# A change to a kernel

A Trainium2 kernel in Tile. Each change is traced through the code before it is run; then its result is given, and at the end why.

## The inputs

From the reference program:

~~~python
D_MODEL = 1024
BATCH = 1
SEQ = 1024
DEPTH = 2
N_MIXERS = 4
GROUP_W = D_MODEL // N_MIXERS
HEAD_DIM = 64
N_HEADS = GROUP_W // HEAD_DIM
NORM_EPS = 1e-6
RWKV_W_RANK = 32
RWKV_A_RANK = 32
RWKV_G_RANK = 64
RWKV_GN_EPS = 64e-5
SB_BLOCK = 128
ML_CHUNK = 64
ML_CONV = 4
GATE_CAP = 15.0
DSA_BLOCK = 128
IDX_HEADS = 4
IDX_DIM = 32
TOPK_MAX = 256
ROPE_THETA = 10000.0
N_GROUPS = 4
EXP_PER_GROUP = 8
N_EXPERTS = N_GROUPS * EXP_PER_GROUP
EXPERT_FF = D_MODEL // 2
TOP_IN_GROUP = 2
MOE_BLOCK = 128
A_SIZES = (GROUP_W, GROUP_W, GROUP_W, RWKV_W_RANK, RWKV_A_RANK, RWKV_G_RANK)
B_SIZES = (GROUP_W, GROUP_W, GROUP_W)
C_SIZES = (GROUP_W, GROUP_W, GROUP_W, GROUP_W, N_HEADS, N_HEADS)
D_SIZES = (GROUP_W, HEAD_DIM, HEAD_DIM, IDX_HEADS * IDX_DIM, IDX_DIM, IDX_HEADS)
A_COLS = sum(A_SIZES)
B_COLS = sum(B_SIZES)
C_COLS = sum(C_SIZES)
D_COLS = sum(D_SIZES)
P_TOTAL = A_COLS + B_COLS + C_COLS + D_COLS
kernel_name = "hymba_style_rwkv7_stickbreak_mlstm_dsa_hmoe"
~~~

The reference program's inputs, by name, type and shape:

~~~text
x: float32 [1, 1024, 1024]
c: float32 [1, 1024]
ada_w: float32 [2, 1024, 6144]
ada_b: float32 [2, 6144]
norm1_g: float32 [2, 1024]
norm2_g: float32 [2, 1024]
w_in: float32 [2, 1024, 3244]
rk_mu: float32 [2, 896]
rk_w0: float32 [2, 256]
rk_w2: float32 [2, 32, 256]
rk_a0: float32 [2, 256]
rk_a2: float32 [2, 32, 256]
rk_g2: float32 [2, 64, 256]
rk_kk: float32 [2, 256]
rk_ka: float32 [2, 256]
rk_rk: float32 [2, 256]
rk_ln_g: float32 [2, 256]
rk_ln_b: float32 [2, 256]
sb_norm_g: float32 [2, 256]
ml_conv_w: float32 [2, 4, 512]
ml_conv_b: float32 [2, 512]
ml_ig_b: float32 [2, 4]
ml_fg_b: float32 [2, 4]
ml_norm_g: float32 [2, 256]
ds_qn_g: float32 [2, 64]
ds_kn_g: float32 [2, 64]
ds_out_g: float32 [2, 256]
w_out: float32 [2, 1024, 1024]
moe_wg: float32 [2, 1024, 4]
moe_bg: float32 [2, 4]
moe_we: float32 [2, 1024, 32]
moe_be: float32 [2, 32]
moe_w1: float32 [2, 32, 1024, 512]
moe_w3: float32 [2, 32, 1024, 512]
moe_w2: float32 [2, 32, 512, 1024]
~~~

## The kernel

This version passes the check below. Parts that the changes do not touch are left out, as marked.

~~~python
import math
from contextlib import ExitStack
import numpy as np
import concourse.bass as bass
import concourse.tile as tile
from concourse import mybir
from concourse._compat import with_exitstack
F32 = mybir.dt.float32
F32R = mybir.dt.float32r
BF16 = mybir.dt.bfloat16
I32 = mybir.dt.int32
U32 = mybir.dt.uint32
# ... lines 13 to 18 left out
P = 128
S = 1024
D = 1024
NT = 8
L_LAYERS = 2
SLOT = 1056
NEG = -1.0e30
A0, B0, C0, D0 = 0, 896, 1664, 2696
# ... lines 27 to 30 left out
PARAM_ROWS = [("mu", 7), ("w0", 2), ("a0", 2), ("kk", 2), ("ka", 2), ("rk", 2), ("lng", 2), ("lnb", 2),
              ("sbg", 2), ("cw", 16), ("cb", 4), ("mlg", 2), ("dsg", 2), ("n1", 8), ("n2", 8)]
PARAM_OFF = {}
_o = 0
for _n, _k in PARAM_ROWS:
    PARAM_OFF[_n] = _o
# ... lines 37 to 74 left out
class K:
    def __init__(self, ctx, tc, nbig, nmed, consts_dram):
        self.tc, self.nc, self.n = tc, tc.nc, 0
        self.ctx = ctx
        self.bigp = ctx.enter_context(tc.tile_pool(name="big", bufs=nbig))
        self.medp = ctx.enter_context(tc.tile_pool(name="med", bufs=nmed))
        self.cp = ctx.enter_context(tc.tile_pool(name="cp", bufs=1))
# ... lines 82 to 96 left out
    def big(self, name, cols=SLOT, dt=F32):
        t = self.bigp.tile([P, cols], dt, tag="big", name=self.uid(name))
        return t
    def small(self, name, cols, bufs=2, dt=F32, parts=P):
        if cols > 160:
            return self.medp.tile([parts, cols], dt, tag="med", name=self.uid(name))
        return self.sp.tile([parts, cols], dt, tag=f"s_{name}", name=self.uid(name), bufs=bufs)
    def med(self, name, cols=512, dt=F32):
        return self.small(name, cols, dt=dt)
    def psum(self, tag, cols=512):
        return self.ps.tile([P, cols], F32, tag=tag, name=self.uid(tag), bufs=PSB[tag])
# ... lines 108 to 116 left out
    def tr(self, out, in_):
        n, o = in_.shape[0], in_.base_partition()
        self.pe += n / 1200
        return self.nc.tensor.transpose(out, in_, self.c("ident")[o:o + n, o:o + n])
# ... lines 121 to 136 left out
        V = self.nc.vector
        n = x.shape[1]
        t = self.small(f"nw{n}", n, bufs=4)
        V.tensor_scalar(x, x, eps, None, op0=ALU.add)
        self.act(out, x, AF.Ln)
        self.act(out, out, AF.Exp, scale=-0.5)
        V.tensor_tensor(t, out, out, op=ALU.mult)
        V.tensor_tensor(t, t, x, op=ALU.mult)
        V.tensor_scalar(t, t, -0.5, 1.5, op0=ALU.mult, op1=ALU.add)
        V.tensor_tensor(out, out, t, op=ALU.mult)
# ... lines 147 to 158 left out
    live = [[0.0, total, g] for g, total in streams]
    while live:
        s = min(live, key=lambda x: x[0] / x[1])
        before = k.pe
# ... lines 163 to 171 left out
def drain(gens):
    gens = list(gens)
    while gens:
        for g in list(gens):
            try:
                next(g)
            except StopIteration:
                gens.remove(g)
# ... lines 180 to 184 left out
class Rwkv:
    def __init__(self, k, pc, lw, rst, tk, l):
        self.k, self.pc, self.lw, self.rst = k, pc, lw, rst
# ... lines 188 to 216 left out
    def prep(self, ct, hf):
        k, nc, pc = self.k, self.k.nc, self.pc
        V, G = nc.vector, nc.gpsimd
# ... lines 220 to 242 left out
        G.tensor_scalar(ks, a, pc("ka", ct), pc("oka", ct), op0=ALU.mult, op1=ALU.add)
        V.tensor_tensor(ks, ks, kr, op=ALU.mult)
# ... lines 245 to 247 left out
        mid, fx, e0 = f[:, 0:8], f[:, 8:16], f[:, 24:25]
        V.tensor_copy(mid, c3[:, :, 31])
        V.tensor_tensor(c3, c3, mid.unsqueeze(2).to_broadcast([P, 8, 64]), op=ALU.subtract)
# ... lines 251 to 270 left out
        V.tensor_tensor(kn, kn, a, op=ALU.mult)
        V.tensor_tensor(kn, kn, cs, op=ALU.mult)
# ... lines 273 to 275 left out
        V.tensor_tensor(ks, ks, cs, op=ALU.mult)
# ... lines 277 to 279 left out
        V.tensor_tensor(bon, pb, v, op=ALU.mult)
# ... lines 281 to 283 left out
    def unit(self, ct, hf, nb):
        k, nc, j = self.k, self.k.nc, self.job[ct, hf]
        V, G = nc.vector, nc.gpsimd
        ts = slice(128 * nb, 128 * nb + 128)
        ar, be, ka, v, y = j["ar"][:, nb], j["be"], j["ka"], j["v"], self.y[ct, hf]
        pt = k.psum("pj").rearrange("p (x c) -> p x c", x=4)
        for i, src in enumerate((ar[:, 0, :], be[:, ts], ka[:, ts], v[:, ts])):
# ... lines 291 to 362 left out
        for c, py in zip(ch, pys):
# ... lines 364 to 377 left out
        if nb == 0 and hf:
            s1 = k.small("st", 64, bufs=4)
            V.tensor_scalar(s1, s, j["e0"], None, op0=ALU.mult)
            s = s1
        py = k.psum("b", 128)
        for c in range(2):
# ... lines 384 to 390 left out
            s1 = k.small("st", 64, bufs=4)
# ... lines 392 to 405 left out
    def out(self, ct, hf, part):
        k, pc, j = self.k, self.pc, self.job[ct, hf]
        t = slice(256 * part, 256 * part + 256)
        y, V = self.y[ct, hf][:, t], k.nc.vector
# ... lines 410 to 422 left out
        V.tensor_tensor(y, sq, pg, op=ALU.mult)
        self.done.add((ct, hf, part))
        yield
    def run(self, width=3):
        self.job = {}
        jobs = [(ct, hf) for hf in range(2) for ct in range(2)]
        yield from self.prep(*jobs[0])
        units = [(ct, 0, nb) for ct in range(2) for nb in range(4)] + [(ct, 1, nb) for nb in range(4) for ct in range(2)]
        ahead = {(0, 0, 1): jobs[1], (1, 0, 0): jobs[2], (1, 0, 2): jobs[3]}
        live, side = [], []
        while units or live or side:
            while units and len(live) < width and units[0][:2] in self.job and "bon" in self.job[units[0][:2]]:
                u = units.pop(0)
                live.append((u, self.unit(*u)))
                if u in ahead:
                    side.append(self.prep(*ahead[u]))
            for it in list(live):
                try:
                    next(it[1])
                    yield
                except StopIteration:
                    live.remove(it)
                    if it[0][2] % 2:
                        side.append(self.out(*it[0][:2], it[0][2] // 2))
            for g in list(side):
                try:
                    next(g)
                    yield
                except StopIteration:
                    side.remove(g)
def head_norm(k, y, g, extra=None, eps=None):
    V = k.nc.vector
# ... lines 455 to 462 left out
    V.scalar_tensor_tensor(y, y, g, sq, op0=ALU.mult, op1=ALU.mult)
class Stick:
    def __init__(self, k, pc):
        self.k, self.pc = k, pc
        self.qk, self.y, self.done = {}, {}, set()
    def unit(self, i, h, py):
        k, nc = self.k, self.k.nc
        V, G = nc.vector, nc.gpsimd
# ... lines 471 to 485 left out
        G.tensor_tensor(e[:, dg], e[:, dg], k.c("sl"), op=ALU.mult)
# ... lines 487 to 490 left out
        G.tensor_tensor(z[:, dg], z[:, dg], k.c("sl"), op=ALU.mult)
        yield
        at = e
        for o in range(0, kl, 512):
            n = min(512, kl - o)
            pt = k.psum("a", n)
            for b in range(n // 128):
                k.tr(pt[:, 128 * b:128 * b + 128], z[:, o + 128 * b:o + 128 * b + 128])
# ... lines 499 to 503 left out
    def run(self, tk, l):
        k = self.k
        groups = [(f, ct) for f in range(2) for ct in range(2)]
        self.load(tk, l, *groups[0])
        for g, (f, ct) in enumerate(groups):
            if g > 1:
                self.load(tk, l, f, ct)
            n = 4 * f + 4
            self.v = k.big("sv", 128 * n).rearrange("p (n c) -> p n c", n=n)
            k.nc.sync.dma_start(self.v, tk.pk[l][0:128 * n, 128 * ct:128 * ct + 128].rearrange("(n p) c -> p n c", p=P))
            y = self.y[ct, f] = k.med("yb")
            for i in range(4 * f, 4 * f + 4):
                if i == 2 and g == 0:
                    self.load(tk, l, *groups[1])
                py = k.psum("t", 128)
                gens = [self.unit(i, 2 * ct + h, py) for h in range(2)]
                while gens:
                    for n in list(gens):
                        try:
                            next(n)
                            yield
                        except StopIteration:
                            gens.remove(n)
                k.ev(y[:, 128 * (i % 4):128 * (i % 4) + 128], py)
            head_norm(k, y, self.pc("sbg", ct), eps=self.eps)
            self.done.add((ct, f))
            yield
    def load(self, tk, l, f, ct):
        k = self.k
        rows = lambda j, h, x: tk.rows(l, "b", 4 * x + j)[64 * h:64 * h + 64]
        dma = lambda t, src: k.nc.sync.dma_start(t.bitcast(F32), src)
# ... lines 535 to 549 left out
class Mlstm:
    def __init__(self, k, pc, gb, idb, mneg4, tk, l):
        self.k, self.pc, self.gb = k, pc, gb
# ... lines 553 to 555 left out
        self.gt = k.small("gates", 64, bufs=1)
    def take_t(self, j, h, ps):
        k, nc = self.k, self.k.nc
        V, G = nc.vector, nc.gpsimd
        x, a = k.med("cx", 515), k.med("ca")
        if h == 0:
            G.memset(x[:, 0:3], 0.0)
        else:
            G.tensor_copy(x[:, 0:3], self.x[:, 512:515])
        self.x = x
        k.act(x[:, 3:515], ps)
        w = lambda i: self.pc("cw", 4 * i + j)
        G.tensor_scalar(a, x[:, 3:515], w(3), self.pc("cb", j), op0=ALU.mult, op1=ALU.add)
# ... lines 569 to 578 left out
    def gates(self):
        k, nc = self.k, self.k.nc
        V = nc.vector
# ... lines 582 to 587 left out
        k.tr(pg[0:32, 0:128], g[:, 0:32])
        k.tr(pg[0:32, 128:256], g[:, 32:64])
# ... lines 590 to 594 left out
        V.tensor_tensor_scan(ml, lf, li, initial=NEG, op0=ALU.add, op1=ALU.max)
        yield
        pe = k.psum("b", 128)
        k.tr(pe[0:1, 0:32], b[:, 127:128])
        k.tr(pe[0:1, 32:64], ml[:, 127:128])
# ... lines 600 to 609 left out
        pc = k.psum("b", 128)
        k.mm(pc[0:32, 0:1], row[:, 64:96], one[0:1, 0:1])
        k.mm(pc[0:32, 1:2], row[:, 160:192], one[0:1, 0:1])
        k.mm(pc[:, 2:34], one[0:1, 0:128], row[:, 128:160])
        col = k.small("col", 2, bufs=1, parts=32)
        V.tensor_copy(col, pc[0:32, 0:2])
        self.sold = k.small("sold", 16, bufs=1).rearrange("p (j c) -> p j c", j=2)
        for q in range(2):
            hs = slice(64 * q, 64 * q + 64)
            V.tensor_copy(self.sold[hs], pc[hs, 2:34].rearrange("p (c j q) -> p q j c", j=2, q=2)[:, q])
        yield
        V.scalar_tensor_tensor(m, b, col[:, 0:1], ml, op0=ALU.add, op1=ALU.max)
        V.tensor_tensor(bm, b, m, op=ALU.subtract)
        self.bm = bm
        st = k.small("gst", 128, bufs=1)
# ... lines 625 to 628 left out
        pt = k.psum("b", 128)
        k.tr(pt, st)
        gc = k.small("gcol", 128, bufs=1)
# ... lines 632 to 635 left out
    def chunk(self, c):
        k, nc = self.k, self.k.nc
        V = nc.vector
# ... lines 639 to 646 left out
        w = k.small("mw", 512, bufs=2).rearrange("p (h t) -> p h t", h=4)
# ... lines 648 to 673 left out
        if c < 7:
            pt = k.psum("b", 256)
            for j in range(2):
                k.tr(pt[:, 128 * j:128 * j + 128], kk[j][:, ts])
            kw = k.small("kw", 256, bufs=2).rearrange("p (h c) -> p h c", h=4)
# ... lines 679 to 683 left out
            cn = k.small("mst", 130, bufs=2).rearrange("p (j c) -> p j c", j=2)
# ... lines 685 to 692 left out
    def finish(self, f):
        k, nc = self.k, self.k.nc
        V = nc.vector
        num = self.num[f].rearrange("p n h c -> p (n h) c")
        dd = k.small("dd", 64, bufs=2)
# ... lines 698 to 703 left out
        V.tensor_reduce(ms, sq, axis=AX.X, op=ALU.add)
        V.tensor_tensor(d, d, d, op=ALU.mult)
# ... lines 706 to 712 left out
        for j in range(2):
            pt = k.psum("a")
            for n in range(4):
                k.tr(pt[:, 128 * n:128 * n + 128], s4[:, n, j])
            self.y[j, f] = k.med("yc")
            k.act(self.y[j, f], pt, scale=self.pc("mlg", j))
# ... lines 719 to 731 left out
    def run(self):
        k = self.k
        yield from self.gates()
        self.num = [k.big("num", 1040).rearrange("p (n h c) -> p n h c", n=4, h=4) for _ in range(2)]
        for c in range(8):
            yield from self.chunk(c)
            if c % 4 == 2:
                self.so[c // 4] = self.tk.load_k(self.l, 512, c // 4)
            if c % 4 == 3:
                yield from self.finish(c // 4)
TOPK = 256
class Dsa:
    def __init__(self, k, pc, gain, rope, zero_dneg):
        self.k, self.pc, self.gain = k, pc, gain
        self.rope = rope
        self.zd = zero_dneg
        self.wi = k.small("dwi", 32, bufs=1)
        self.v = k.med("dv").rearrange("p (n c) -> p n c", n=8)
        self.ssum = k.small("dsum", 32, bufs=1)
    def rope_to(self, i, a, o, table, tmp):
        V = self.k.nc.vector
        n, f = a.shape[1], a.shape[2] // 2
        cos, sin = (self.rope[table][:, x, i, :] for x in range(2))
# ... lines 755 to 759 left out
        V.tensor_tensor(o, o, tmp, op=ALU.add)
    def norm_rope(self, i, ps, n, gain, o, x, sq):
        k, V = self.k, self.k.nc.vector
        k.act(x, ps.rearrange("p (h c) -> p h c", h=n))
        ms = k.small("dms", 8, bufs=2)
# ... lines 765 to 768 left out
        k.nc.gpsimd.tensor_tensor(x, x, gain, op=ALU.mult)
# ... lines 770 to 774 left out
    def i_later(self, i, ps):
        k = self.k
        V = k.nc.vector
        if i == 0:
            self.kh, self.kl, self.ki = (k.big(n, S, F32R) for n in ("dkh", "dkl", "dki"))
# ... lines 780 to 784 left out
        V.tensor_scalar(self.wi[:, 4 * i:4 * i + 4], ps[:, 288:292], 4 ** -0.5 * 32 ** -0.5, None, op0=ALU.mult)
        kx = k.med("dkx", 384)
        sk, xk = kx[:, 0:128], kx[:, 128:384].rearrange("p (h c) -> p h c", h=4)
        self.norm_rope(i, ps[:, 0:64], 1, self.gain[:, 4:5], xk[:, 0:1], xk[:, 2:3], xk[:, 3:4])
        V.tensor_copy(xk[:, 1], xk[:, 0])
        self.rope_to(i, y, yr[:, 0:5], 1, yr[:, 5:10])
        s = k.med("ds")
# ... lines 792 to 799 left out
        pt, p2 = k.psum("a"), k.psum("b", 256)
        for h in range(4):
            k.tr(pt[:, 128 * h:128 * h + 128], s[:, 128 * h:128 * h + 128])
        k.tr(p2[:, 0:128], sk)
        k.tr(p2[:, 128:256], kx[:, 128:256])
# ... lines 805 to 809 left out
    def q_later(self, i, ps):
        k = self.k
        x, xr = (k.med(n).rearrange("p (h c) -> p h c", h=8) for n in ("dx", "dxr"))
        self.norm_rope(i, ps, 4, self.gain[:, 0:4], xr[:, 0:4], x[:, 0:4], x[:, 4:8])
# ... lines 814 to 816 left out
        pt, st = k.psum("b"), k.med("dst", 512, F32R)
        for h in range(4):
            k.tr(pt[:, 128 * h:128 * h + 128], xd[:, h].rearrange("p d c -> p (d c)"))
# ... lines 820 to 823 left out
    def score(self, i):
        k, nc = self.k, self.k.nc
        V = nc.vector
        kl = 128 * (i + 1)
        acc = self.sc[i]
        for h in range(4):
            w = self.wi[:, 4 * i + h:4 * i + h + 1]
# ... lines 831 to 848 left out
    def search(self):
        k, nc = self.k, self.k.nc
        V = nc.vector
        tiles = [7, 4, 2, 6, 5, 3]
        t = k.small("dth", 54, bufs=1)
        cnt, sg, tt, k1, ml, thr, half_n = (t[:, 6 * i:6 * i + 6] for i in range(7))
        mi = k.small("dmi", 18, bufs=1, dt=I32)
# ... lines 856 to 866 left out
        def counts(keys, val, g):
            for j in range(3 * g, 3 * g + 3):
                i, v = tiles[j], val[:, j:j + 1]
                if j % 3 == 0:
                    k.act(ajunk[:, :width(i)], keys[i], AF.Sign, scale=-1.0, bias=v, accum_out=cnt[:, j:j + 1])
                else:
                    V.tensor_scalar(junk[j % 3 - 1][:, :width(i)], keys[i], v, None, op0=ALU.is_ge, op1=ALU.add,
                                    accum_out=cnt[:, j:j + 1])
# ... lines 875 to 883 left out
        def fix(g):
            s = slice(3 * g, 3 * g + 1)
            V.scalar_tensor_tensor(cnt[:, s], cnt[:, s], -0.5, half_n[:, s], op0=ALU.mult, op1=ALU.add)
        for i in tiles:
            k.act(key[i], half[i][:, :, 1])
        for j, i in enumerate(tiles):
            V.tensor_scalar(junk[1][:, :width(i)], key[i], 0.0, None, op0=ALU.is_ge, op1=ALU.add, accum_out=cnt[:, j:j + 1])
        V.tensor_scalar(sg, cnt, float(TOPK), 2.0, op0=ALU.is_ge, op1=ALU.mult)
# ... lines 892 to 895 left out
        def upper(g):
            s = slice(3 * g, 3 * g + 3)
            for bit in range(30, 14, -1):
# ... lines 899 to 906 left out
                V.scalar_tensor_tensor(tt[:, s], cnt[:, s], 0.5 - TOPK, sg[:, s], op0=ALU.add, op1=ALU.mult)
# ... lines 908 to 921 left out
        def lower(g):
            s = slice(3 * g, 3 * g + 3)
            for bit in range(15, -1, -1):
# ... lines 925 to 929 left out
                V.tensor_tensor(k1[:, s], cnt[:, s], tt[:, s], op=ALU.add)
# ... lines 931 to 938 left out
        V.tensor_tensor(m, m, li, op=ALU.bitwise_or)
        V.tensor_scalar(c, m, 0x7fffffff, None, op0=ALU.bitwise_and)
        V.tensor_scalar(k1, c, float(1 << 24), None, op0=ALU.is_ge)
        V.tensor_tensor(thr, m.bitcast(F32), k1, op=ALU.mult)
        self.neg = key
        for j, i in enumerate(tiles):
            n = width(i)
            s = self.sc[i][:, :n]
            V.tensor_scalar(key[i], s, thr[:, j:j + 1], None, op0=ALU.is_gt, op1=ALU.add, accum_out=cnt[:, j:j + 1])
            V.tensor_scalar(k1[:, j:j + 1], cnt[:, j:j + 1], -1.0, float(TOPK), op0=ALU.mult, op1=ALU.add)
# ... lines 949 to 955 left out
    def unit(self, i, h, py):
        k, nc = self.k, self.k.nc
        V = nc.vector
# ... lines 959 to 962 left out
        neg = self.neg[i] if i >= 2 else self.zd[:, 256 - kl:256]
        z = k.big("dz")
        mx = k.small("dmx", 2, bufs=4)
# ... lines 966 to 973 left out
        nb = k.small("dnb", 1, bufs=4)
# ... lines 975 to 977 left out
        at = k.big("dat")
        for o in range(0, kl, 512):
            n = min(512, kl - o)
            pt = k.psum("a", n)
            for b in range(n // 128):
                k.tr(pt[:, 128 * b:128 * b + 128], z[:, o + 128 * b:o + 128 * b + 128])
# ... lines 984 to 993 left out
    def run(self):
        k = self.k
        self.y, self.q = {}, {}
        groups = [(f, ct) for f in range(2) for ct in range(2)]
        self.load(*groups[0])
        for g, (f, ct) in enumerate(groups):
            y = self.y[ct, f] = k.med("yd")
            for i in range(4 * f, 4 * f + 4):
                if i % 4 == 2 and g < 3:
                    self.load(*groups[g + 1])
                py = k.psum("t", 128)
                gens = [self.unit(i, 2 * ct + h, py) for h in range(2)]
                while gens:
                    for n in list(gens):
                        try:
                            next(n)
                            yield
                        except StopIteration:
                            gens.remove(n)
                k.ev(y[:, 128 * (i % 4):128 * (i % 4) + 128], py)
            if ct:
                yield from self.finish(f)
    def finish(self, f):
        k = self.k
        ps = k.psum("b")
        for n in range(4):
            k.tr(ps[0:4, 128 * n:128 * n + 128], self.ssum[:, 4 * (4 * f + n):4 * (4 * f + n) + 4])
        s2 = k.med("ds2")[0:4]
        k.act(s2, ps[0:4], AF.Square, scale=1e-3)
        for ct in range(2):
            head_norm(k, self.y[ct, f], self.pc("dsg", ct), extra=(k.c("ep", 4)[:, 128 * ct:128 * ct + 128], s2), eps=0.0)
            yield
NE = 32
class Moe:
    def __init__(self, k, l, ins, xs, h2d, wr, rb):
        self.k, self.l, self.ins, self.xs, self.h2d = k, l, ins, xs, h2d
# ... lines 1030 to 1038 left out
        V = self.k.nc.vector
        V.tensor_tensor(key, eq, io, op=ALU.mult)
        V.tensor_reduce(mn, key, axis=AX.X, op=ALU.min)
        V.tensor_tensor(key, key, mn.unsqueeze(2).to_broadcast([P, NT, n]), op=ALU.is_equal)
        V.tensor_tensor(eq, eq, key, op=ALU.mult)
    def route(self):
        k, nc = self.k, self.k.nc
        V = nc.vector
# ... lines 1047 to 1051 left out
        G, E = self.lg[:, :, 0:4], self.lg[:, :, 4:36].rearrange("p n (g e) -> p n g e", g=4)
# ... lines 1053 to 1060 left out
        V.tensor_reduce(gm, G, axis=AX.X, op=ALU.max)
        V.tensor_tensor(dg, G, bc(gm, 4), op=ALU.subtract)
        k.act(ex, dg, AF.Exp)
        V.tensor_reduce(gs, ex, axis=AX.X, op=ALU.add)
        V.tensor_scalar(dg, dg, 0.0, None, op0=ALU.is_ge)
# ... lines 1066 to 1068 left out
        V.tensor_tensor(p4, E, dg.unsqueeze(3).to_broadcast([P, NT, 4, 8]), op=ALU.mult)
        es = take(64).rearrange("p (n e) -> p n e", n=NT)
        V.tensor_reduce(es, p4.rearrange("p n g e -> p n e g"), axis=AX.X, op=ALU.add)
        V.tensor_reduce(gm, es, axis=AX.X, op=ALU.max)
        V.tensor_tensor(es, es, bc(gm, 8), op=ALU.subtract)
# ... lines 1074 to 1077 left out
        V.tensor_reduce(gm, es, axis=AX.X, op=ALU.max)
        V.tensor_tensor(oh[0], es, bc(gm, 8), op=ALU.is_equal)
        self.first(oh[0], 8, key8, mn, iob)
        V.scalar_tensor_tensor(es, oh[0], -4.0, es, op0=ALU.mult, op1=ALU.add)
        V.tensor_reduce(v2, es, axis=AX.X, op=ALU.max)
        V.tensor_tensor(oh[1], es, bc(v2, 8), op=ALU.is_equal)
        self.first(oh[1], 8, key8, mn, iob)
        V.tensor_tensor(den, gm, v2, op=ALU.add)
        V.tensor_tensor(den, den, gs, op=ALU.mult)
        V.reciprocal(den, den)
        gate = [gm, v2]
        V.tensor_tensor(gm, gm, den, op=ALU.mult)
        V.tensor_tensor(v2, v2, den, op=ALU.mult)
# ... lines 1091 to 1096 left out
        V.tensor_tensor(sm, A[0], A[1], op=ALU.add)
# ... lines 1098 to 1106 left out
        self.cnt = pos[:, 8]
        T = k.big("rs", 1024).rearrange("p (n c x e) -> p n c x e", n=NT, c=2, x=2)
        pc = k.small("pc", 16).rearrange("p (c n) -> p c n", c=2)
        tid = k.c("tokid").rearrange("p (n c) -> p n c", c=2)
        tmp = prod[:, 768:1024].rearrange("p (n e) -> p n e", n=NT)
        for c in range(2):
# ... lines 1113 to 1115 left out
            V.tensor_reduce(pc[:, c, :], tmp, axis=AX.X, op=ALU.add)
        self.A, self.pcs = A, pc
        self.code = k.small("code", 32, bufs=1).rearrange("p (n c x) -> p n c x", n=NT, c=2)
# ... lines 1119 to 1123 left out
        for t in range(NT):
            for c in range(2):
                ohp = k.small("ohp", 128, bufs=3)
                V.tensor_scalar(ohp, k.c("iota"), pc[:, c, t:t + 1], None, op0=ALU.is_equal)
# ... lines 1128 to 1130 left out
    def slots(self, ps, n):
        k, V = self.k, self.k.nc.vector
# ... lines 1133 to 1140 left out
        V.tensor_scalar(gi, ci, 1, None, op0=ALU.logical_shift_right)
        V.tensor_copy(w, gi)
        V.tensor_scalar(em, code, 0.5, None, op0=ALU.is_lt)
        dummy = k.small("sdm", 1)
        V.tensor_scalar(dummy, k.c("tokid")[:, 0:1], 0.5, float(S) - 0.5, op0=ALU.mult, op1=ALU.add)
        V.scalar_tensor_tensor(w, em, dummy, w, op0=ALU.mult, op1=ALU.add)
        V.tensor_copy(si, w)
        return gi, si, gate
    def spill(self):
        k, V = self.k, self.k.nc.vector
# ... lines 1151 to 1153 left out
        V.tensor_scalar(rem, self.cnt, float(P), None, op0=ALU.is_gt)
        for b in range(2, NT):
            V.scalar_tensor_tensor(rem, self.cnt, float(P * b), rem, op0=ALU.is_gt, op1=ALU.add)
        V.tensor_tensor_scan(off, rem, rem, initial=0.0, op0=ALU.add, op1=ALU.bypass)
# ... lines 1158 to 1163 left out
        V.tensor_reduce(eb, m, axis=AX.X, op=ALU.add)
        V.tensor_scalar(eb, eb, 31.0, None, op0=ALU.min)
        V.tensor_copy(self.ti[:, 32:48], eb)
        V.tensor_tensor(off, off, rem, op=ALU.subtract)
# ... lines 1168 to 1171 left out
        pos, blk, of = pl[:, 0], pl[:, 1], pl[:, 2]
# ... lines 1173 to 1182 left out
        V.tensor_tensor(blk, blk, of, op=ALU.add)
        yield
        ps = k.psum("b", 32)
        for c in range(2):
# ... lines 1187 to 1191 left out
            for t in range(NT):
                oh = k.small("ohp", 128, bufs=3)
# ... lines 1194 to 1201 left out
    def overflow(self, gt2):
        k, nc, tc = self.k, self.k.nc, self.k.tc
        V = nc.vector
# ... lines 1205 to 1207 left out
        with tc.For_i(0, n, 1):
# ... lines 1209 to 1218 left out
            def load(_, w, q):
                if w < 2:
                    return (w1, w3)[w][bass.ds(e, 1), 256 * q:256 * q + 256, :].rearrange("o (a p) f -> p (o a) f", p=P)
                return w2[bass.ds(e, 1), 128 * q:128 * q + 128, :].rearrange("o p f -> p (o f)")
# ... lines 1223 to 1229 left out
            h = self.t_mid(self.up(x, lambda: early and [early.pop(0), early.pop(0)] or next_w(),
                                   lambda: w2s.extend(next_w() for _ in range(2))))
            self.after = None
            self.down(h, lambda: w2s.pop(0) if w2s else next_w(), ix[:, 1:2], gate, gt2)
# ... lines 1234 to 1238 left out
    def t_in(self, xg):
        k = self.k
        xh, xl = k.big("xh", 1024, F32R), k.big("xl", 1024, F32R)
        for q in range(2):
            pt = k.psum("a", 512)
            for j in range(4):
                k.tr(pt[:, 128 * j:128 * j + 128], xg[:, 512 * q + 128 * j:512 * q + 128 * j + 128])
            s = slice(512 * q, 512 * q + 512)
            self.split(xh[:, s], xl[:, s], pt)
        return xh, xl
    def up(self, x, next_w, before=None):
        k, V = self.k, self.k.nc.vector
# ... lines 1251 to 1271 left out
    def t_mid(self, h):
        k = self.k
        pt = k.psum("b", 512)
        for j in range(4):
            k.tr(pt[:, 128 * j:128 * j + 128], h[:, 128 * j:128 * j + 128])
        hh, hl = k.small("hh", 512, dt=F32R), k.small("hl", 512, dt=F32R)
        self.split(hh, hl, pt)
        return hh, hl
    def down(self, h, next_w, si, gate, gt2):
        k, V = self.k, self.k.nc.vector
        hh, hl = h
        py = [k.psum("t", 512) for _ in range(2)]
# ... lines 1284 to 1290 left out
        for n in range(2):
            ns = slice(512 * n, 512 * n + 512)
            V.scalar_tensor_tensor(yo[:, ns], py[n], gate, gt2[:, ns], op0=ALU.mult, op1=ALU.mult)
        k.nc.gpsimd.indirect_dma_start(out=self.xs, out_offset=bass.IndirectOffsetOnAxis(ap=si.bitcast(U32), axis=0),
                                       in_=yo, in_offset=None, compute_op=ALU.add)
    def stream(self, keys, load, ahead):
        k, nc = self.k, self.k.nc
        raws = []
        def fetch():
            if keys:
                e, w, q = keys.pop(0)
                raw = k.big("wr", 1024)
                dst = raw.rearrange("p (a f) -> p a f", a=2) if w < 2 else raw
                nc.sync.dma_start(dst, load(e, w, q))
                raws.append((w, raw))
        for _ in range(ahead):
            fetch()
        def next_w():
            fetch()
            w, raw = raws.pop(0)
            self.nsplit += 1
            out = []
            for a in range(2):
                wh, wl = k.med("wh", 512, F32R), k.med("wl", 512, F32R)
                r = raw[:, 512 * a:512 * a + 512]
# ... lines 1316 to 1324 left out
            return out
        return next_w
    def split(self, hi, lo, src):
        k = self.k
        a = k.act(hi, src)
        d = k.nc.vector.tensor_tensor(lo, src, hi.bitcast(F32), op=ALU.subtract)
        self.last = [getattr(i, "ins", i) for i in (a, d)]
    nsplit, after = 0, None
    def run(self, gt2):
        k, l = self.k, self.l
        w1, w3, w2 = (self.ins[n][l] for n in ("moe_w1", "moe_w3", "moe_w2"))
        def load(e, w, q):
            if w < 2:
                return (w1, w3)[w][e, 256 * q:256 * q + 256, :].rearrange("(a p) f -> p a f", p=P)
            return w2[e, 128 * q:128 * q + 128, :]
        up = lambda e: [(e, w, q) for q in range(4) for w in range(2)]
        down = lambda e: [(e, 2, q) for q in range(4)]
        keys = up(0)
        for e in range(1, NE):
            keys += up(e) + down(e - 1)
        keys += down(NE - 1)
        next_w = self.stream(keys, load, 9)
        col = lambda t, e: t[:, e:e + 1]
        xg = {e: self.gather(col(self.gi, e)) for e in range(2)}
        x = {0: self.t_in(xg.pop(0))}
        h = {}
        sp = self.spill()
        yield
        for e in range(NE + 1):
            if e > 3:
                next(sp, None)
            if e + 2 < NE:
                xg[e + 2] = self.gather(col(self.gi, e + 2))
            if e < NE:
                up_h = self.up(x.pop(e), next_w)
            if e + 1 < NE:
                x[e + 1] = self.t_in(xg.pop(e + 1))
            if e:
                self.down(h.pop(e - 1), next_w, col(self.si, e - 1), col(self.gate, e - 1), gt2)
            if e < NE:
                h[e] = self.t_mid(up_h)
            yield
        k.mark(f"over{l}")
        self.overflow(gt2)
NBIG, NMED = 23, 38
AHEAD = 6.0
NAMES = ["x", "c", "ada_w", "ada_b", "norm1_g", "norm2_g", "w_in", "rk_mu", "rk_w0", "rk_w2", "rk_a0", "rk_a2", "rk_g2",
# ... lines 1372 to 1374 left out
PARAM_IN = {"mu": "rk_mu", "w0": "rk_w0", "a0": "rk_a0", "kk": "rk_kk", "ka": "rk_ka", "rk": "rk_rk", "lng": "rk_ln_g",
            "lnb": "rk_ln_b", "sbg": "sb_norm_g", "cw": "ml_conv_w", "cb": "ml_conv_b", "mlg": "ml_norm_g",
            "dsg": "ds_out_g", "n1": "norm1_g", "n2": "norm2_g"}
PT = {"a": 0, "gd": 768, "sg": 896, "aa": 1152, "b": 1408, "c": 2432, "d": 2944}
PT_ROWS = 3456
class Trunk:
    def __init__(self, ctx, tc, ins, out):
        self.tc, self.nc, self.ins, self.out = tc, tc.nc, ins, out
        self.k = K(ctx, tc, NBIG, NMED, ins["consts"])
        self.dp = ctx.enter_context(tc.tile_pool(name="dp", bufs=1, space=DRAM))
        dt = lambda n, s: self.dp.tile(s, F32, name=n)
        self.modd = [dt(f"modd{l}", [6 * D]) for l in range(2)]
        self.xs = [dt("xs0", [S + P, D]), out[0]]
        self.h2d = [dt(f"h2d{l}", [S, D]) for l in range(2)]
        self.pt = [dt(f"pt{l}", [PT_ROWS, S]) for l in range(2)]
        self.pk = [dt(f"pk{l}", [S, 768]) for l in range(2)]
        self.setup()
# ... lines 1392 to 1408 stand in the diff
        k.act(cs[:, 0:8], pt[:, 0:8], AF.Sigmoid)
        V.tensor_tensor(cs[:, 8:16], cs[:, 0:8], pt[:, 0:8], op=ALU.mult)
# ... lines 1411 to 1426 stand in the diff
        self.rst = cp.tile([P, S], BF16, name="rst")
        G.memset(self.rst, 1.0)
        self.one = cp.tile([P, P], F32, name="one")
        G.memset(self.one, 1.0)
        G.memset(self.rst.rearrange("p (c l) -> p c l", l=64)[:, :, 0], 0.0)
        self.idb = cp.tile([P, P], BF16, name="idb")
        V.tensor_copy(self.idb, k.c("ident"))
        self.mneg4 = cp.tile([P, 4, P], BF16, name="mneg4")
        V.tensor_copy(self.mneg4, k.c("mneg").unsqueeze(1).to_broadcast([P, 4, P]))
# ... lines 1436 to 1441 stand in the diff
            nc.gpsimd.dma_start(self.xs[l][S:S + P, :], z)
    def small_weights(self, l):
        nc, ins = self.nc, self.ins
        tile_of = lambda n, c: self.k.cp.tile([P, c], F32, tag=n, name=f"{n}{l}")
        self.lw = tile_of("lw", 256)
        for a, b, n in ((0, 32, "rk_w2"), (32, 64, "rk_a2"), (64, 128, "rk_g2")):
            nc.scalar.dma_start(self.lw[a:b], ins[n][l])
        g = tile_of("gain", 320)
        nc.scalar.dma_start(g[:, 0:64], ins["ds_qn_g"][l].partition_broadcast(P))
        nc.scalar.dma_start(g[:, 256:320], ins["ds_kn_g"][l].partition_broadcast(P))
        for h in range(1, 4):
            nc.gpsimd.tensor_scalar(g[:, 64 * h:64 * h + 64], g[:, 0:64], 1.0, None, op0=ALU.mult)
        self.gain = g.rearrange("p (h c) -> p h c", h=5)
        self.gb = tile_of("gb", 8)
        nc.scalar.dma_start(self.gb[:, 0:4], ins["ml_ig_b"][l].partition_broadcast(P))
        nc.scalar.dma_start(self.gb[:, 4:8], ins["ml_fg_b"][l].partition_broadcast(P))
        self.wr = tile_of("wr", 288).rearrange("p (k e) -> p k e", k=8)
        nc.scalar.dma_start(self.wr[:, :, 0:4], ins["moe_wg"][l].rearrange("(k p) e -> p k e", p=P))
        nc.scalar.dma_start(self.wr[:, :, 4:36], ins["moe_we"][l].rearrange("(k p) e -> p k e", p=P))
        self.rb = tile_of("rb", 36)
        nc.scalar.dma_start(self.rb[:, 0:4], ins["moe_bg"][l].partition_broadcast(P))
        nc.scalar.dma_start(self.rb[:, 4:36], ins["moe_be"][l].partition_broadcast(P))
    def pc(self, l):
        def get(n, j):
            if n == "omu":
                return self.drv[:, l, j:j + 1]
            if n == "oka":
                return self.drv[:, l, 7 + j:8 + j]
            o = 64 * l + PARAM_OFF[n] + j
            return self.prm[:, o:o + 1]
# ... lines 1472 to 1474 left out
        V = nc.vector
# ... lines 1476 to 1491 left out
            V.tensor_tensor(m, p, ab, op=ALU.add)
            nc.sync.dma_start(self.modd[l][c0:c0 + 2048].rearrange("(a f) -> a f", a=4), m[0:P:32, :])
            yield
    def mod(self, l, i):
        t = self.k.big("mod", 1024)
# ... lines 1497 to 1504 stand in the diff
        k, V = self.k, self.nc.vector
        ms = k.small("nms", 2, bufs=4)
# ... lines 1507 to 1529 stand in the diff
        ahead = normed(0)
        for g in range(4):
            ht, ahead = ahead, normed(g + 1) if g < 3 else None
            for j0 in range(0, 8, 2):
                p = k.psum("a").rearrange("p (j t) -> p j t", j=2)
                for j in range(2):
                    for i in range(2):
                        c = 128 * (j0 + j)
                        k.tr(p[:, j, 128 * i:128 * i + 128], ht[i][:, c:c + 128])
                for j in range(2):
                    hi, lo = (self.part(x, j0 + j, 256 * g, 256) for x in (self.hh, self.hl))
                    b = sh[:, j0 + j:j0 + j + 1]
                    k.act(hi, p[:, j], AF.Identity, bias=b)
                    nc.vector.scalar_tensor_tensor(lo, p[:, j], b, hi.bitcast(F32), op0=ALU.add, op1=ALU.subtract)
            yield
    def part(self, h, j, t0, n):
        return h[j][0][:, t0:t0 + n] if len(h[j]) == 1 else h[j][t0 // 512][:, t0 % 512:t0 % 512 + n]
    def fetch(self, l, c0, n):
        k, raws = self.k, []
        for k0 in range(0, 8, 528 // n):
            m = min(528 // n, 8 - k0)
            raw = k.med("wr", m * n)
            self.nc.sync.dma_start(raw.rearrange("p (a c) -> p a c", c=n),
                                   self.ins["w_in"][l, 128 * k0:128 * (k0 + m), c0:c0 + n].rearrange("(a p) c -> p a c", p=P))
            raws.append(raw)
        return raws
    def split(self, raws, n, eng):
        k, out = self.k, []
        for raw in raws:
            hi, lo = k.med("wh", raw.shape[1], F32R), k.med("wl", raw.shape[1], F32R)
            k.act(hi, raw)
            eng.tensor_tensor(lo, raw, hi.bitcast(F32), op=ALU.subtract)
            out += [(hi[:, i:i + n], lo[:, i:i + n]) for i in range(0, raw.shape[1], n)]
        return out
# ... lines 1564 to 1593 left out
    def proj_i(self, d, w):
        later = []
        for i in range(8):
            p = self.k.psum("pj", 292)
            self.tok_mm(p, i, w)
            later.append(d.take_i(i, p))
            if i % 2:
                for _ in range(2):
                    if len(later) > 2:
                        next(later.pop(0), None)
                yield
        for t in later:
            next(t, None)
            yield
    def proj_q(self, d, m, w):
        later = []
        for i in range(8):
# ... lines 1611 to 1614 left out
            if i > 1:
                next(later.pop(0), None)
# ... lines 1617 to 1620 left out
    def proj_rest(self, l, jobs):
        eng = lambda i: self.nc.gpsimd if i < 9 else self.nc.vector
        raws = [self.fetch(l, *j[:2]) for j in jobs[:2]]
        w = [self.split(raws[0], jobs[0][1], eng(0))]
        for i, (c0, n, f) in enumerate(jobs):
            if i + 2 < len(jobs):
                raws.append(self.fetch(l, *jobs[i + 2][:2]))
            if i + 1 < len(jobs):
                w.append(self.split(raws[i + 1], jobs[i + 1][1], eng(i + 1)))
# ... lines 1630 to 1635 left out
    def load_t(self, l, name, i):
        t = self.k.big("ld", S)
# ... lines 1638 to 1641 left out
    def load_k(self, l, col, f):
        t = self.k.big("ld", 1024).rearrange("p (n c) -> p n c", n=4)
        self.nc.sync.dma_start(t, self.pk[l][512 * f:512 * f + 512, col:col + 256].rearrange("(n p) c -> p n c", p=P))
        return t
    def layer(self, l):
# ... lines 1647 to 1662 stand in the diff
            hi, lo = k.med("sth", 512, F32R), k.med("stl", 512, F32R)
            scale = 0.125 if j < 2 else 1.0
            k.act(hi, ps, scale=scale)
            nc.vector.scalar_tensor_tensor(lo, ps, scale, hi.bitcast(F32), op0=ALU.mult, op1=ALU.subtract)
            for x, st in enumerate((hi, lo)):
# ... lines 1668 to 1672 left out
        jobs = (bq[:1] + by_k(B0 + 512, 0, AF.Copy) + [(D0 - 8, 264, lambda w: self.proj_q(ds, ml, w))]
# ... lines 1674 to 1679 left out
        def select():
            yield from ds.scores()
            yield from ds.search()
            yield from ds.run()
        k.mark(f"select{l}")
        weave(k, (self.proj_rest(l, jobs), 257), (select(), 244))
        sb = Stick(k, pc)
        sb.eps = self.eps[:, 0:1]
        both = lambda y, c: [y[c, 0], y.get((c, 1))]
        x0 = self.ins["x"][0] if l == 0 else self.xs[l - 1][0:S]
        ys, gt1 = {}, []
        moe = Moe(k, l, ins, self.xs[l], self.h2d[l], self.wr, self.rb)
        moe.ones = self.one
        def rest():
            ys[6], ys[7] = (both(ds.y, c) for c in range(2))
            ml.load(self, l)
            yield from ml.run()
            ys[4], ys[5] = (both(ml.y, c) for c in range(2))
            yield from sb.run(self, l)
        def outs():
# ... lines 1700 to 1703 left out
            yield from self.w_part(l, (4, 5), (0, 1), ys, self.xs[l], gt1[0])
# ... lines 1705 to 1707 left out
            yield from self.w_part(l, (2, 3), (0,), ys, self.xs[l], gt1[0])
            yield from done(rw, 0, 1)
            ys[0], ys[1] = (both(rw.y, ct) for ct in range(2))
            yield from self.w_part(l, (0, 1), (0,), ys, self.xs[l], gt1[0])
            m2 = self.mods2(l)
            later = []
            for i in range(4):
                later.append(self.norm2(l, i, self.tokens_x(l, i), m2, moe))
                next(later[-1])
                yield AHEAD
                if i:
                    yield from later.pop(0)
            yield from done(sb, 1)
            ys[2], ys[3] = (both(sb.y, ct) for ct in range(2))
            yield from self.w_part(l, (2, 3), (1,), ys, self.xs[l], gt1[0])
            w = [self.w_cols(l, (0, 1), n, gt1[0]) for n in range(2)]
            for part in range(2):
# ... lines 1725 to 1727 left out
                for i in (4 + 2 * part, 5 + 2 * part):
# ... lines 1729 to 1731 left out
                    nc.sync.dma_start(self.xs[l][128 * i:128 * i + 128, :], xt)
                    later.append(self.norm2(l, i, xt, m2, moe))
                    next(later[-1])
                    yield AHEAD
                    if len(later) > 1:
                        yield from later.pop(0)
            for g in later:
                yield from g
        def mods():
            if l == 0:
                yield from self.ada(0, [1])
            gt1.append(self.mod(l, 2))
            if l == 0:
                yield from self.ada(0, [2])
                yield from self.ada(1, [0, 1, 2])
        k.mark(f"mix{l}")
        weave(k, (rw.run(), 260), (rest(), 130), (mods(), 250 if l == 0 else 1), (outs(), 140))
        k.mark(f"route{l}")
        drain([moe.route()])
        k.mark(f"moe{l}")
        gt2 = self.mod(l, 5)
        drain([moe.run(gt2)])
    def w_cols(self, l, js, n, gt1):
        k, nc, w = self.k, self.k.nc, {}
        ns = slice(512 * n, 512 * n + 512)
        for j0 in range(js[0], js[-1] + 1, 2):
            hi, lo = k.big("woh", 1024, F32R), k.big("wol", 1024, F32R)
            for j in range(2):
                c, raw = slice(512 * j, 512 * j + 512), k.med("wo")
                nc.sync.dma_start(raw, self.ins["w_out"][l, 128 * (j0 + j):128 * (j0 + j) + 128, ns])
                nc.gpsimd.tensor_tensor(raw, raw, gt1[:, ns], op=ALU.mult)
                k.act(hi[:, c], raw)
                nc.vector.tensor_tensor(lo[:, c], raw, hi[:, c].bitcast(F32), op=ALU.subtract)
# ... lines 1765 to 1785 left out
    def w_part(self, l, js, fs, ys, src, gt1):
# ... lines 1787 to 1790 left out
        tiles = [i for f in fs for i in range(4 * f, 4 * f + 4)]
        for n in range(2):
            ns = slice(512 * n, 512 * n + 512)
            for i in tiles:
                t = slice(128 * i, 128 * i + 128)
                x = k.med("xp")
                nc.sync.dma_start(x, src[t, ns])
                self.w_add(x, i, w[n], y)
                nc.sync.dma_start(self.xs[l][t, ns], x)
# ... lines 1800 to 1802 left out
    def mods2(self, l):
        return self.scale_of(l, 4, "norm2_g"), self.mod(l, 3)
    def norm2(self, l, i, xt, m2, moe):
# ... lines 1806 to 1813 left out
        for q in range(2):
            p = k.psum("a")
            for j in range(4):
                k.tr(p[:, 128 * j:128 * j + 128], h[:, 512 * q + 128 * j:512 * q + 128 * j + 128])
            k.act(hT[:, 512 * q:512 * q + 512], p)
        moe.logits(i, hT)
        yield
    def tokens_x(self, l, i):
        x = self.k.big("x", 1024)
        self.k.nc.sync.dma_start(x, self.xs[l][128 * i:128 * i + 128, :])
        return x
# ... lines 1825 to 1830 stand in the diff
    Trunk(ctx, tc, ins, out).run()
def kernel(**inputs):
    import concourse.bacc as bacc
    from concourse.bass_utils import run_bass_kernel_spmd
    nc = bacc.Bacc("TRN2", target_bir_lowering=False, num_devices=1)
    host = {n: np.ascontiguousarray(inputs[n]) for n in NAMES}
    host["consts"], host["rope"] = CONSTS, rope_table()
    arrays, ins = {}, {}
    for n, a in host.items():
        arrays[f"in_{n}_dram"] = a
        ins[n] = nc.dram_tensor(f"in_{n}_dram", a.shape, mybir.dt.from_np(a.dtype), kind="ExternalInput").ap()
    out = nc.dram_tensor("out_0_dram", (1, S + P, D), F32, kind="ExternalOutput").ap()
# ... lines 1843 to 1845 left out
    return np.ascontiguousarray(r.results[0]["out_0_dram"][:, :S])
~~~

## The check

Each version is built for the chip and then run in the instruction-level simulator with its race detector on. The run must end, and the outputs must be finite and agree with the reference within bounds. A version can fail by a data race, a semaphore race, a deadlock, NaN or inf, wrong values, a read of memory that it has not written, or a refusal by the build. The simulator fills memory that was never written with NaN and refuses most reads of bytes that still belong to an earlier tile. Tile gives a tile its slot at its first write; tiles of one tag take their slots in the order in which the code first writes them, while other ready work may be reordered; a deadlock over slots is found when the kernel is built.

## Change 1, to the kernel above

~~~diff
--- before.py
+++ after.py
@@ -1392,17 +1392,17 @@
     def setup(self):
         k, nc, ins = self.k, self.nc, self.ins
         V, G, cp = nc.vector, nc.gpsimd, k.cp
-        raw = k.big("prow", 128)
-        G.memset(raw, 0.0)
         cr = k.big("crow", 128)
         G.memset(cr, 0.0)
         nc.scalar.dma_start(cr[0:8], ins["c"].rearrange("o (n p) -> (o n) p", p=P))
+        self.raw = k.big("prow", 128)
+        G.memset(self.raw, 0.0)
         for l in range(L_LAYERS):
             for n, cnt in PARAM_ROWS:
                 src = ins[PARAM_IN[n]][l]
                 src = src.rearrange("t (n p) -> (t n) p", p=P) if n == "cw" else src.rearrange("(n p) -> n p", p=P)
                 o = 64 * l + PARAM_OFF[n]
-                nc.scalar.dma_start(raw[o:o + cnt], src)
+                nc.gpsimd.dma_start(self.raw[o:o + cnt], src)
         pt = k.psum("b", 128)
         k.tr(pt, cr)
         cs = k.small("cs", 16, bufs=1)
@@ -1411,16 +1411,6 @@
         self.cz = cp.tile([P, 8, 32], F32, name="cz")
         G.memset(self.cz, 0.0)
         V.tensor_copy(self.cz[:, :, 0], cs[:, 8:16])
-        pt = k.psum("b", 128)
-        k.tr(pt, raw)
-        self.prm = cp.tile([P, 128], F32, name="prm")
-        V.tensor_copy(self.prm, pt)
-        self.drv = cp.tile([P, 2, 10], F32, name="drv")
-        for l in range(2):
-            o = 64 * l
-            V.tensor_scalar(self.drv[:, l, 0:7], self.prm[:, o:o + 7], -1.0, 1.0, op0=ALU.mult, op1=ALU.add)
-            o += PARAM_OFF["ka"]
-            V.tensor_scalar(self.drv[:, l, 7:9], self.prm[:, o:o + 2], -1.0, 1.0, op0=ALU.mult, op1=ALU.add)
         self.eps = cp.tile([P, 2], F32, name="eps")
         G.memset(self.eps[:, 0:1], 1e-6)
         G.memset(self.eps[:, 1:2], 64e-5)
@@ -1436,6 +1426,19 @@
         self.zd = cp.tile([P, 256], F32, name="zd")
         G.memset(self.zd[:, 0:128], 0.0)
         V.tensor_copy(self.zd[:, 128:256], k.c("dneg"))
+    def params(self):
+        k, nc, ins = self.k, self.nc, self.ins
+        V, G, cp = nc.vector, nc.gpsimd, k.cp
+        pt = k.psum("b", 128)
+        k.tr(pt, self.raw)
+        self.prm = cp.tile([P, 128], F32, name="prm")
+        V.tensor_copy(self.prm, pt)
+        self.drv = cp.tile([P, 2, 10], F32, name="drv")
+        for l in range(2):
+            o = 64 * l
+            V.tensor_scalar(self.drv[:, l, 0:7], self.prm[:, o:o + 7], -1.0, 1.0, op0=ALU.mult, op1=ALU.add)
+            o += PARAM_OFF["ka"]
+            V.tensor_scalar(self.drv[:, l, 7:9], self.prm[:, o:o + 2], -1.0, 1.0, op0=ALU.mult, op1=ALU.add)
         z = k.big("zero", 1024)
         G.memset(z, 0.0)
         for l in range(2):
@@ -1497,8 +1500,9 @@
         self.nc.sync.dma_start(t, self.modd[l][D * i:D * i + D].partition_broadcast(P))
         return t
     def scale_of(self, l, i, g):
-        s, b = self.mod(l, i), self.k.big("ng", 1024)
+        b = self.k.big("ng", 1024)
         self.nc.sync.dma_start(b, self.ins[g][l].partition_broadcast(P))
+        s = self.mod(l, i)
         self.nc.vector.scalar_tensor_tensor(s, s, 1.0, b, op0=ALU.add, op1=ALU.mult)
         return s
     def norm(self, x, s, h):
@@ -1507,23 +1511,36 @@
         k.act(h, x, AF.Square, scale=1.0 / 32, accum_out=ms[:, 0:1])
         k.rsqrt(ms[:, 1:2], ms[:, 0:1], 1e-6)
         V.scalar_tensor_tensor(h, x, ms[:, 1:2], s, op0=ALU.mult, op1=ALU.mult)
-    def hidden(self, l):
+    def x_tile(self, l, i):
+        x = self.k.big("x", 1024)
+        src = self.ins["x"][0] if l == 0 else self.xs[l - 1][0:S]
+        self.nc.sync.dma_start(x, src[128 * i:128 * i + 128, :])
+        return x
+    def head(self, l):
         k, nc = self.k, self.nc
-        s1 = self.scale_of(l, 1, "norm1_g")
+        self.x = [self.x_tile(l, i) for i in range(2)] if l == 0 else []
+        self.wi = self.split(self.fetch(l, D0 + 256, 292), 292, nc.gpsimd)
+        self.s1 = self.scale_of(l, 1, "norm1_g")
         row = k.small("shr", 128, bufs=1, parts=8)
         nc.sync.dma_start(row, self.modd[l][0:D].rearrange("(n p) -> n p", p=P))
         p = k.psum("b", 8)
         k.tr(p, row)
-        sh = k.small("shc", 8, bufs=1)
-        nc.vector.tensor_copy(sh, p)
-        src = self.ins["x"][0] if l == 0 else self.xs[l - 1][0:S]
+        self.sh = k.small("shc", 8, bufs=1)
+        nc.vector.tensor_copy(self.sh, p)
+        self.rope = [k.med("rope"), k.med("rope", 256)]
+        nc.sync.dma_start(self.rope[0], self.ins["rope"][:, 0:512])
+        nc.sync.dma_start(self.rope[1], self.ins["rope"][:, 512:768])
+        self.x += [self.x_tile(l, i) for i in range(len(self.x), 4)]
+        self.small_weights(l)
+    def hidden(self, l):
+        k, nc = self.k, self.nc
+        s1, sh = self.s1, self.sh
         self.hh, self.hl = ([[k.big(n, S, F32R)] if j < 5 else [k.med(n, 512, F32R) for _ in range(2)] for j in range(8)]
                             for n in ("hh", "hl"))
         def normed(g):
             ht = []
             for i in range(2 * g, 2 * g + 2):
-                x, h = k.big("x", 1024), k.big("h", 1024)
-                nc.sync.dma_start(x, src[128 * i:128 * i + 128, :])
+                x, h = self.x.pop(0) if self.x else self.x_tile(l, i), k.big("h", 1024)
                 self.norm(x, s1, h)
                 ht.append(h)
             return ht
@@ -1647,16 +1664,11 @@
         k, nc, ins = self.k, self.nc, self.ins
         pc = self.pc(l)
         k.mark(f"hidden{l}")
-        self.small_weights(l)
-        wi = self.split(self.fetch(l, D0 + 256, 292), 292, nc.gpsimd)
         ml = Mlstm(k, pc, self.gb, self.idb, self.mneg4.rearrange("p h t -> p (h t)"), self, l)
         ml.idb_one = self.one
-        rope = [k.med("rope"), k.med("rope", 256)]
-        nc.sync.dma_start(rope[0], ins["rope"][:, 0:512])
-        nc.sync.dma_start(rope[1], ins["rope"][:, 512:768])
-        ds = Dsa(k, pc, self.gain, [r.rearrange("p (x n c) -> p x n c", x=2, n=8) for r in rope], self.zd)
+        ds = Dsa(k, pc, self.gain, [r.rearrange("p (x n c) -> p x n c", x=2, n=8) for r in self.rope], self.zd)
         ds.rows = lambda h: self.rows(l, "d", h)
-        drain([self.hidden(l), self.proj_i(ds, wi)])
+        drain([self.hidden(l), self.proj_i(ds, self.wi)])
         rw = Rwkv(k, pc, self.lw, self.rst, self, l)
         rw.eps = self.eps[:, 1:2]
         def take_b(j, h, ps):
@@ -1825,6 +1837,9 @@
     def run(self):
         drain([self.ada(0, [0])])
         for l in range(L_LAYERS):
+            self.head(l)
+            if l == 0:
+                self.params()
             self.layer(l)
 @with_exitstack
 def trunk_kernel(ctx, tc, ins, out):
~~~

### Trace

**Step 1. The hunks in order.**
- `setup`: `crow` comes before `prow`, which becomes `self.raw` (tag `big`, 23 slots). The parameter loads move from the `nc.scalar` queue to `nc.gpsimd`.
- `setup` loses the transpose of `raw`, `prm` and `drv`. The new `params` holds them (one PSUM `b` tile, two `cp` tiles) and also the `zero` tile with the pad-row writes to `xs[l]`.
- `scale_of`: tile `ng` is written before `mod`.
- `x_tile` and `head` are new. `head` holds up to four `x` tiles, the `wi` split, `s1`, `row`, `sh`, `rope` and `small_weights`. `hidden` takes `s1`, `sh` and `x` from attributes.
- `layer`: `small_weights`, the `wi` split and `rope` leave it and attributes are read instead.
- `run`: `ada(0,[0])`, then `head(0)`, `params()`, `layer(0)`, `head(1)`, `layer(1)`.

**Step 2. Is every row of `self.raw` written before the transpose?**
`G.memset(self.raw, 0.0)` covers all 128 rows. The counts in `PARAM_ROWS` are 7, then eight 2s (16), then 16, 4, 2, 2, 8, 8, which makes 63. Layer 0 fills rows 0..62 and layer 1 rows 64..126. Rows 63 and 127 stay zero. The first trip writes `raw[0:7]` from `mu`; a middle one, `cw` with `l=0`, has offset 7+16=23 and writes 23..38; the last, `n2` with `l=1`, has offset 55 and writes 119..126. Source and destination are both [cnt,128] in F32, so the move to SWDGE needs neither cast nor accumulate, and it is no transpose. The rows are disjoint.

**Step 3. Are the loads ordered after the memset and before the transpose?**
The memset and the DMA issue share the Pool engine, but issue order is not completion order. Each DMA writes a tile that the memset wrote, and `k.tr(pt, self.raw)` reads it, so Tile records the write-after-write and read-after-write edges and emits the waits. None of these instructions lies in a critical section. The waits follow the accesses, so changing the queue leaves no old wait stranded.

**Step 4. Who reads `prm` or `drv` before `params` runs?**
`pc(l)` returns the closure `get`, which reads `self.prm` only when called. In `run`, `params()` follows `head(0)` and precedes `layer(0)`, where `pc = self.pc(l)` stands. `head` calls `x_tile`, `fetch`, `split`, `scale_of` and `small_weights`, and none of these calls `pc`. The rest of `setup` uses `cs`, constants and `k.c`. `ada(0,[0])` runs earlier and lies partly in left-out lines; its printed end uses `p` and `ab`, not the parameters. No printed reader comes too early.

**Step 5. Could `self.raw`, held across `ada` and `head`, starve tag `big`?**
It takes one of 23 slots until the transpose in `params`. In `head(0)` the big tiles are first written in the order `x0, x1, ng, mod, x2, x3`: six, plus `raw`, is seven, then `zero` makes eight. The number `ada` needs is in left-out lines. The same generator also runs inside the `mix` weave, beside the big tiles of `Rwkv`, `Mlstm` and `Stick`, so its need cannot be near 22. `raw` waits for its own loads and for the transpose in `params`.

**Step 6. Big slots in `hidden`.**
`normed(0)` pops `x0` and `x1` and writes two `h`. With `g=0`, `normed(1)` pops `x2` and `x3` and writes two more. The ten `hh`/`hl` bigs (j<5, two names) are then first written by `k.act(hi, ...)` and the subtraction.
- g=0 peak: s1, four `h`, two `x`, ten = 17.
- g=1: `self.x` is empty, so `x_tile(l, 4)` and `x_tile(l, 5)` run: again 17.
- g=3: `ahead` is None, so no tile is added.

The three `dkh/dkl/dki` tiles add three to that. Preloading adds at most the two early `x`, which are free after `norm`. An `x` tile that `head` preloads is first written before the `hh` tiles of its layer and waits for none of them, and its last reader, `norm`, waits for none of them either, so preloading it closes no cycle with them.

**Step 7. Med slots.**
`fetch(l, 2952, 292)` gives `528//292 = 1`, so eight raws; `split` writes sixteen `wh`/`wl`. Rope adds two, `dv` one, and `hidden` 3·2·2 = 12. The held count is 16+2+1+12 = 31 of 38, with the raws transient. The sequence (raws, split, rope, then the rest) is the sequence of the old `layer`, since `Mlstm.__init__` shows only a `gates` tile in tag `s_gates`. The row tile has 128 columns and stays out of `med`.

**Step 8. `scale_of` reordered.**
Does writing `ng` first change who must wait? Both slots are needed before the multiply in either order, and neither release depends on the other being absent. `mods2` calls it in the mix phase with the same pair. `mod` still reads `modd[l]`, a DRAM tile whose writer is traced before it: for l=0 `ada(0,[0])` covers columns 0..2047, which include D·0 and D·1.

**Step 9. Layer 1 sources.**
`head(1)` is traced after `layer(0)` has drained `moe.run`, including `overflow`. Its `x_tile` reads `self.xs[0][0:S]`, the same read as the old `src`. The scatter-adds write the whole `self.xs`, so the overlap is seen and the read waits for them. With l=1 `self.x` starts empty and `range(0, 4)` loads tiles 0..3: indices agree with `normed`'s `i`. With l=0 it holds 0,1 and `range(2, 4)` adds 2,3.

**Step 10. `small_weights` moved later in trace order.**
Tags `lw`, `gain`, `gb`, `wr`, `rb` each have one slot. `head(1)` writes them after all traced readers in layer 0, and `Mlstm`, `Dsa`, `Rwkv` and `Moe` are built in `layer(1)`, after those writes. `self.gain` and `self.gb` therefore name the new tiles. The one slot per tag waits for the old tile's last reader, all earlier work.

**Step 11. Pad rows, names and operands.**
`zero` is written to `xs[l][S:S+P]` in `params`, before any MoE scatter, which occurs in `layer`. `self.rope`, `self.wi`, `self.s1`, `self.sh` and `self.x` are set in `head` before their reads. GpSimd touches only SBUF in the moved lines; both PSUM copies are on Vector. No block left in `layer` names the old `rope` or `wi`; in left-out lines this cannot be seen.

**Step 12. Weighing.**
No printed line gives a fault. The riskiest new access is `k.tr(pt, self.raw)`, now far from its loads and fed from another queue; the memset over all rows and the traced dependency on the tile close it. The remaining risk is the hidden slot need of `ada` while `raw` is held, and an unseen name. The forecast is that the version passes.

Verdict before the run: it passes the check (chance of passing: 88 in 100).

### Result

The version passed the check.

## Why change 1 passed

A near version deadlocked:

~~~text
DeadlockException: Deadlock detected!
Tile wh4654_18840 (needed by I-18791, BassTileLoopBlock from kernel.py::1208) is waiting for a slot of tag 'med' of pool 'med' (bufs=38); only 20 of that tag's slots are held (by ovg2504_12012, ovx2503_12011, rope4182_17315, rope4183_17316, wh4166_17283, wh4168_17287, wh4170_17291, wh4172_17295, wh4174_17299, wh4176_17303, wh4178_17307, wh4180_17311, wl4167_17284, wl4169_17288, wl4171_17292, wl4173_17296, wl4175_17300, wl4177_17304, wl4179_17308, wl4181_17312), but this control-flow block can't start until as many are free as its body uses.
[cut]
~~~

From that version to this one (the hunks that bear on the fault; 4 others are left out):

~~~diff
--- before.py
+++ after.py
@@ -1331,5 +1331,5 @@
         self.last = [getattr(i, "ins", i) for i in (a, d)]
     nsplit, after = 0, None
-    def run(self, gt2, mid):
+    def run(self, gt2):
         k, l = self.k, self.l
         w1, w3, w2 = (self.ins[n][l] for n in ("moe_w1", "moe_w3", "moe_w2"))
@@ -1354,6 +1354,4 @@
             if e > 3:
                 next(sp, None)
-            if e == 26 and mid:
-                mid()
             if e + 2 < NE:
                 xg[e + 2] = self.gather(col(self.gi, e + 2))
@@ -1764,5 +1763,5 @@
         k.mark(f"moe{l}")
         gt2 = self.mod(l, 5)
-        drain([moe.run(gt2, (lambda: self.head(l + 1)) if l + 1 < L_LAYERS else None)])
+        drain([moe.run(gt2)])
     def w_cols(self, l, js, n, gt1):
         k, nc, w = self.k, self.k.nc, {}
@@ -1838,7 +1837,8 @@
     def run(self):
         drain([self.ada(0, [0])])
-        self.head(0)
-        self.params()
         for l in range(L_LAYERS):
+            self.head(l)
+            if l == 0:
+                self.params()
             self.layer(l)
 @with_exitstack
~~~

The version holds because `run` calls `self.head(l)` only after `self.layer(l - 1)` has returned. `head(1)` is thus traced after `moe.run`, including `overflow` and its `with tc.For_i(0, n, 1):`.

`head` leaves 18 `med` tiles held: eight `wh`, eight `wl` and two `rope`. They are freed only after `proj_i` and the `Dsa` work of `layer(1)`. That work needs the normed rows of `xs[0]`, which the loop's scatter-adds may still change.

The near version called `mid()` at `e == 26`, so `head(1)` came before the loop. Its message lists `ovg`, `ovx`, two `rope`, eight `wh` and eight `wl`: 20 of 38 held and 18 free. The message states the rule: the block cannot start until as many slots are free as its body uses. So the body needs more than 18; its exact need is not printed. The loop waited for tiles whose readers come after the loop.

Without `head`'s 18 tiles, the same list would leave 36 free. Four other hunks between the two versions are not printed, and no run isolates them. That they play no part is likely: the message itself lists the 18 tiles of `head` as held at the loop.

On a chip. No chip run of this version is shown, and a pass in the simulator leaves that open.

The trace in hindsight. The forecast was right. Step 9 came nearest: `head(1)` is traced "after `layer(0)` has drained `moe.run`, including `overflow`". It used that only for the data in `xs[0]`. Step 7 counted the 16+2 held `med` tiles but never set them against the loop, and step 12 named `k.tr(pt, self.raw)` the riskiest access.

Step 11 is false: "GpSimd touches only SBUF in the moved lines". Its DMA queue also writes DRAM through `nc.gpsimd.dma_start(self.xs[l][S:S+P, :], z)` and reads the parameters from DRAM.

Step 5's "cannot be near 22" was a guess about `ada`, and step 8's columns 0..2047 rest on a left-out `c0`. The pass settles both doubts only as far as this check goes, and likewise the unseen names.

To carry over. When a change fetches the next layer's tiles early, find every Tile control-flow block traced between their first write and last reader, and count the slots of each tag still held there against what the block's body needs.
